# A change to a kernel

A Trainium2 kernel in Tile for eight cores. Each change is traced through the code before it is run; then its result is given, and at the end why.

## The inputs

From the reference program:

~~~python
D_MODEL = 1024
BATCH = 1
SEQ = 2048
DEPTH = 1
N_MIXERS = 2
N_LRU = (DEPTH + N_MIXERS - 1) // N_MIXERS
N_SSD = DEPTH // N_MIXERS
CONV_W = 4
EPS = 1e-6
LRU_WIDTH = D_MODEL
LRU_HEADS = 8
LRU_BLOCK = LRU_WIDTH // LRU_HEADS
LRU_C = 8.0
SSD_D_INNER = 2 * D_MODEL
SSD_HEAD_DIM = 64
SSD_HEADS = SSD_D_INNER // SSD_HEAD_DIM
SSD_GROUPS = 4
SSD_HPG = SSD_HEADS // SSD_GROUPS
SSD_STATE = 128
SSD_CHUNK = 128
SSD_CONV_DIM = SSD_D_INNER + 2 * SSD_GROUPS * SSD_STATE
SSD_IN_DIM = SSD_D_INNER + SSD_CONV_DIM + SSD_HEADS
N_EXPERTS = 16
N_EXPERT_GROUPS = 4
EXPERTS_PER_GROUP = N_EXPERTS // N_EXPERT_GROUPS
TOP_K = 2
D_EXPERT = D_MODEL // 4
kernel_name = "hybrid_rglru_ssd_grouped_moe_adaln"
~~~

The reference program's inputs, by name, type and shape, before any split over the cores:

~~~text
x: bfloat16 [1, 2048, 1024]
c: bfloat16 [1, 1024]
ada_w: bfloat16 [1, 1024, 6144]
ada_b: bfloat16 [1, 6144]
norm1_g: bfloat16 [1, 1024]
norm2_g: bfloat16 [1, 1024]
lru_w_in: bfloat16 [1, 1024, 2048]
lru_conv_w: bfloat16 [1, 4, 1024]
lru_conv_b: bfloat16 [1, 1024]
lru_wa: bfloat16 [1, 8, 128, 128]
lru_ba: bfloat16 [1, 1024]
lru_wx: bfloat16 [1, 8, 128, 128]
lru_bx: bfloat16 [1, 1024]
lru_lambda: bfloat16 [1, 1024]
lru_w_out: bfloat16 [1, 1024, 1024]
ssd_w_in: bfloat16 [0, 1024, 5152]
ssd_conv_w: bfloat16 [0, 4, 3072]
ssd_conv_b: bfloat16 [0, 3072]
ssd_dt_bias: bfloat16 [0, 32]
ssd_a_log: bfloat16 [0, 32]
ssd_d: bfloat16 [0, 32]
ssd_norm_g: bfloat16 [0, 2048]
ssd_w_out: bfloat16 [0, 2048, 1024]
router_w: bfloat16 [1024, 16]
router_b: bfloat16 [16]
moe_w_gate: bfloat16 [1, 16, 1024, 256]
moe_w_up: bfloat16 [1, 16, 1024, 256]
moe_w_down: bfloat16 [1, 16, 256, 1024]
final_norm_g: bfloat16 [1024]
~~~

## The kernel

This version passes the check below. Parts that the changes do not touch are left out, as marked.

~~~python
import math
import concourse.bass as bass
from concourse import mybir
BF = mybir.dt.bfloat16
F32 = mybir.dt.float32
I32 = mybir.dt.int32
AF = mybir.ActivationFunctionType
OP = mybir.AluOpType
AX = mybir.AxisListType
EIGHT = ("core_a", "core_b", "hbm")
GROUPS = [list(range(8))]
EPS = 1e-6
TILES = (6, 14)
BATCHES = ((3,), (2, 2, 2, 1))
def input_shard_spec():
    return {
        "lru_conv_w": (None, None, EIGHT),
        "lru_conv_b": (None, EIGHT),
        "lru_wa": (None, EIGHT, None, None),
        "lru_ba": (None, EIGHT),
        "lru_wx": (None, EIGHT, None, None),
        "lru_bx": (None, EIGHT),
        "lru_lambda": (None, EIGHT),
    }
def kernel(tc, ins, outs):
    nc = tc.nc
    out = outs[0]
    pid = nc.partition_id()
    eid = pid // 2
    half = pid % 2
    V, S, G, T = nc.vector, nc.scalar, nc.gpsimd, nc.tensor
    ET = mybir.EngineType
    with (
        tc.sbuf_pool(name="const", bufs=1) as cp,
        tc.sbuf_pool(name="wts", bufs=1) as wp,
        tc.sbuf_pool(name="big", bufs=1) as bp,
        tc.sbuf_pool(name="small", bufs=2) as sp,
        tc.tile_pool(name="dr", bufs=1, space=bass.MemoryType.DRAM) as dp,
        tc.psum_pool(name="ps", bufs=4) as pp,
        tc.psum_pool(name="pa", bufs=2) as ap_,
        tc.psum_pool(name="pt", bufs=2) as tp,
        tc.manual_schedule(engines={ET.PE, ET.Activation, ET.DVE, ET.Pool, ET.SP}),
    ):
        def bank(name):
            return pp.tile([128, 512], F32, name=name, tag="bank")
        def abank(name):
            return ap_.tile([128, 512], F32, name=name, tag="acc")
        def tbank(name):
            return tp.tile([128, 8, 128], BF, name=name, tag="tbank")
        def gate(dst, src):
            V.tensor_copy(dst, src)
        x = ins["x"][0]
        adaw = ins["ada_w"][0].rearrange("(p k) n -> p k n", p=128)
        v = nc.vector
        mx_pool = tc.sbuf_pool(name="mx", bufs=1)
        mp = mx_pool.__enter__()
        xt = []
        xv = x.rearrange("(h s r i) n -> h s r i n", h=2, s=2, r=8)
        ct = cp.tile([128, 8], BF, name="ct")
        def load_x(h):
            t = bp.tile([128, 1024], BF, name=f"x{h}")
            for s in range(2):
                nc.sync.dma_start(out=t[s * 64 : s * 64 + 64, :], in_=xv[h, s, bass.ds(pid, 1)].rearrange("o i n -> (o i) n"))
            xt.append(t)
        S.preload_act_table_set("natural_log_exp_and_others")
        rowsA = cp.tile([16, 128], BF, name="rowsA")
        rowsB = cp.tile([8, 128], BF, name="rowsB")
        warm = cp.tile([128, 1], F32, name="warm")
        V.memset(warm[:], 0.0)
        ones = cp.tile([128, 128], BF, name="ones")
        V.memset(ones[:], 1.0)
        mhalf = cp.tile([128, 1], F32, name="mhalf")
        V.memset(mhalf[:], -0.5)
        epst = cp.tile([128, 1], F32, name="epst")
        V.memset(epst[:], EPS)
        lnh = cp.tile([128, 1], F32, name="lnh")
        V.memset(lnh[:], math.log(0.5))
        identf = cp.tile([128, 128], F32, name="identf")
        G.memset(identf[:], 1.0)
        G.affine_select(out=identf[:], in_=identf[:], compare_op=OP.is_equal, fill=0.0, base=0, pattern=[[-1, 128]], channel_multiplier=1)
        ident = cp.tile([128, 128], BF, name="ident")
        V.tensor_copy(ident[:], identf[:])
        load_x(0)
        S.dma_start(out=ct[:], in_=ins["c"][0].rearrange("(p k) -> p k", p=128))
        adabA = cp.tile([1, 256], BF, name="adabA")
        S.dma_start(out=adabA[:], in_=ins["ada_b"][:, bass.ds(pid * 256, 256)])
        S.activation(warm[:], warm[:], AF.Exp)
        S.dma_start(out=rowsA[0:8, :], in_=ins["norm1_g"][0].rearrange("(k p) -> k p", p=128))
        S.dma_start(out=rowsA[8:16, :], in_=ins["norm2_g"][0].rearrange("(k p) -> k p", p=128))
        adaA = mp.tile([128, 8, 256], BF, name="adaA", tag="ada")
        nc.sync.dma_start(out=adaA[:], in_=adaw[:, :, bass.ds(pid * 256, 256)])
        load_x(1)
        win = mp.tile([128, 8, 2, 128], BF, name="win", tag="win")
        winv = ins["lru_w_in"][0].rearrange("(k p) (t f) -> p k t f", p=128, t=2)
        for t in (1, 0):
            nc.sync.dma_start(out=win[:, :, t, :], in_=winv[:, :, t, bass.ds(pid * 128, 128)])
        for n, nm in ((0, "lru_conv_w"), (4, "lru_conv_b"), (5, "lru_ba"), (6, "lru_bx"), (7, "lru_lambda")):
            src = ins[nm][0] if n == 0 else ins[nm][:, :]
            (G if n in (4, 5, 6) else nc.sync).dma_start(out=rowsB[n : n + src.shape[0], :], in_=src)
        wax = mp.tile([128, 2, 128], BF, name="wax")
        goff = pid * 256 + 2048 + eid // 2 * 2048
        adab = cp.tile([1, 256], BF, name="adab")
        adabB = cp.tile([1, 256], BF, name="adabB")
        rb = cp.tile([1, 16], BF, name="rb")
        rw = cp.tile([128, 8, 16], BF, name="rw")
        def late_loads():
            nc.sync.dma_start(out=wax[:, 0, :], in_=ins["lru_wa"][0, 0])
            nc.sync.dma_start(out=wax[:, 1, :], in_=ins["lru_wx"][0, 0])
            nc.sync.dma_start(out=adab[:], in_=ins["ada_b"][:, bass.ds(goff, 256)])
            nc.sync.dma_start(out=adabB[:], in_=ins["ada_b"][:, bass.ds(pid * 256 + 3072, 256)])
            nc.sync.dma_start(out=rb[:], in_=ins["router_b"].rearrange("(o e) -> o e", o=1))
            nc.sync.dma_start(out=rw[:], in_=ins["router_w"].rearrange("(k p) e -> p k e", p=128))
        def rstd_from(ss, name):
            ms = sp.tile([128, 1], F32, name=f"ms_{name}", tag="ms")
            V.tensor_scalar(ms[:], ss, 1.0 / 1024, EPS, OP.mult, OP.add)
            r = sp.tile([128, 1], F32, name=f"r_{name}", tag="rstd")
            G.tensor_tensor(r[:], ms[:], mhalf[:], OP.pow)
            return r
        hA = [bp.tile([128, 2, 4096], BF, name=f"hA{h}", tag=f"H{h}") for h in range(2)]
        modA = cp.tile([128, 8, 2], F32, name="modA")
        modB = cp.tile([128, 8, 2], F32, name="modB")
        g12 = cp.tile([128, 2, 1024], BF, name="g12")
        Vall = cp.tile([128, 8, 16], BF, name="Vall")
        yr = [bp.tile([128, 8, 128], BF, name=f"yr{h}") for h in range(2)]
        x1d = dp.tile([2048, 1024], BF, name="x1d")
        meta = cp.tile([128, 16, 10], BF, name="meta")
        def send_in(cc, sems, o, i, **kw):
            r = sems.pop(0)
            inc = cc.remote_dma_broadcast_einops(o, i, remote_sem=r, **kw)
            cc.wait_inc(r, inc, acquire=[o])
        def coll(stream, o, i, **kw):
            send_in(rcc, rsems, o, i, **kw)
        cneg = cp.tile([128, 8], F32, name="cneg")
        cond = cp.tile([128, 8], BF, name="cond")
        S.activation(cneg[:], ct[:], AF.Exp, scale=-1.0)
        V.tensor_scalar(cneg[:], cneg[:], 1.0, None, OP.add)
        V.reciprocal(cneg[:], cneg[:])
        V.tensor_tensor(cond[:], cneg[:], ct[:], OP.mult)
        def mod_cols(w, brow, name):
            mps = bank(f"modp{name}")
            for n in range(2):
                for k in range(8):
                    T.matmul(mps[:, n : n + 1], lhsT=w[:, k, n * 128 : n * 128 + 128], rhs=cond[:, k : k + 1], start=(k == 0), stop=False)
                T.matmul(mps[:, n : n + 1], lhsT=brow[0:1, n * 128 : n * 128 + 128], rhs=ones[0:1, 0:1], start=False, stop=True)
            own = cp.tile([128, 2], F32, name=f"mod_own{name}")
            V.tensor_copy(own[:], mps[:, 0:2])
            return own
        def normed(h):
            junk = sp.tile([128, 1024], BF, name="junk", tag="junk", bufs=1)
            ss = sp.tile([128, 1], F32, name="ss", tag="ss")
            S.activation(junk[:], xt[h][:], AF.Square, accum_out=ss[:])
            r = rstd_from(ss[:], f"n1{h}")
            xn = sp.tile([128, 1024], BF, name="xn", tag="xn")
            V.tensor_scalar(xn[:], xt[h][:], r[:], None, OP.mult)
            return xn
        hn = []
        with tc.collective(replica_groups=GROUPS, shared_outs=[hA[0][:], hA[1][:], modA[:]], sems=5, stream="a") as cc:
            sems = list(cc.sems)
            def gather_x(h, xn, between=None):
                pt = tbank(f"pt{h}")
                for k in range(8):
                    T.transpose(pt[:, k, :], xn[:, k * 128 : (k + 1) * 128], ident[:])
                own = mp.tile([128, 2, 8, 64], BF, name=f"own{h}")
                for q in range(2):
                    V.tensor_copy(own[:, q], pt[:, :, q * 64 : q * 64 + 64])
                    send_in(cc, sems, hA[h][:, q].rearrange("p (r f) -> p r f", r=8), own[:, q].rearrange("p k t -> p (k t)"), repeat="R p f -> S p R f")
                    if between is not None and q == 0:
                        between()
                    hn.append(hA[h][:, q].rearrange("p (r k t) -> p r k t", r=8, k=8))
            xTt = []
            def flip_x(h):
                pt = pp.tile([128, 8, 128], BF, name=f"xT{h}", tag="bank")
                for k in range(8):
                    T.transpose(pt[:, k, :], xt[h][:, k * 128 : (k + 1) * 128], ident[:])
                t = mp.tile([128, 8, 128], BF, name=f"xTt{h}")
                S.copy(t[:], pt[:])
                xTt.append(t)
            xn0 = normed(0)
            flip_x(0)
            def send_mod():
                mA = mod_cols(adaA, adabA, "A")
                send_in(cc, sems, modA[:], mA[:], repeat="R p f -> S p R f")
            gather_x(0, xn0, send_mod)
            late_loads()
            xn1 = normed(1)
            flip_x(1)
            for _ in range(2):
                wp_ = bank("wp_")
                T.matmul(wp_[:], lhsT=win[:, 0, 1, :], rhs=win[:, 0:4, 1, :], start=True, stop=True)
            gather_x(1, xn1)
        mid = tc.collective(replica_groups=GROUPS, shared_outs=[g12[:], modB[:], Vall[:], yr[0][:], yr[1][:], x1d[:, :], meta[:]], sems=11, stream="r")
        rcc = mid.__enter__()
        rsems = list(rcc.sems)
        iota = cp.tile([128, 128], I32, name="iota")
        G.iota(iota[:], pattern=[[1, 128]], base=0, channel_multiplier=0)
        pidx = cp.tile([128, 1], I32, name="pidx")
        G.iota(pidx[:], pattern=[[1, 1]], base=0, channel_multiplier=1)
        qi = cp.tile([128, 16], I32, name="qi")
        G.iota(qi[:], pattern=[[1024, 2], [64, 8]], base=0, channel_multiplier=0)
        thi = cp.tile([128, 8, 4, 17], I32, name="thi")
        G.iota(thi[:], pattern=[[0, 8], [0, 4], [128, 17]], base=0, channel_multiplier=0)
        trif = cp.tile([128, 128], F32, name="trif")
        G.memset(trif[:], 1.0)
        G.affine_select(out=trif[:], in_=trif[:], compare_op=OP.is_ge, fill=0.0, base=0, pattern=[[1, 128]], channel_multiplier=-1)
        ltg = cp.tile([128, 4, 4], F32, name="ltg")
        G.memset(ltg[:], 1.0)
        G.affine_select(out=ltg[:], in_=ltg[:], compare_op=OP.is_gt, fill=0.0, base=0, pattern=[[1, 4], [-1, 4]], channel_multiplier=0)
        condr = mp.tile([128, 8, 128], BF, name="condr")
        G.tensor_copy(condr[:], cond[:, :, None].to_broadcast([128, 8, 128]))
        thr = cp.tile([128, 8, 4, 17], F32, name="thr")
        G.tensor_copy(thr[:], thi[:])
        G.affine_select(out=thr[:, 0:4], in_=thr[:, 0:4], compare_op=OP.is_gt, fill=1e9, base=0, pattern=[[1, 4], [-1, 4], [0, 17]], channel_multiplier=0)
        G.affine_select(out=thr[:, 4:8], in_=thr[:, 4:8], compare_op=OP.is_equal, fill=1e9, base=0, pattern=[[1, 4], [-1, 4], [0, 17]], channel_multiplier=0)
# ... lines 214 to 219 left out
        cols = cp.tile([128, 24], F32, name="cols")
# ... lines 221 to 223 left out
        a1 = cp.tile([128, 8], F32, name="a1")
        V.scalar_tensor_tensor(a1[:], shsc[:, 8:16], 1.0, cols[:, 0:8], OP.add, OP.mult)
        b1 = cp.tile([128, 8], BF, name="b1")
        V.tensor_copy(b1[:], shsc[:, 0:8])
        wins = mp.tile([128, 8, 2, 128], BF, name="wins")
        binc = cp.tile([128, 2], F32, name="binc")
        def scaled_in(t):
            for k in range(8):
                V.tensor_scalar(wins[:, k, t], win[:, k, t], a1[:, k : k + 1], None, OP.mult)
            bps = bank("bps")
            for k in range(8):
                T.matmul(bps[:, 0:1], lhsT=win[:, k, t, :], rhs=b1[:, k : k + 1], start=(k == 0), stop=(k == 7))
            V.tensor_copy(binc[:, t : t + 1], bps[:, 0:1])
        scaled_in(1)
        hba = cp.tile([128, 2], F32, name="hba")
        V.tensor_scalar(hba[:], cols[:, 21:23], 0.5, None, OP.mult)
        lam = cols[:, 23:24]
        ab = cp.tile([128, 1], F32, name="ab")
        S.activation(ab[:], lam, AF.Abs)
        ex = cp.tile([128, 1], F32, name="ex")
        S.activation(ex[:], ab[:], AF.Exp, scale=-1.0)
        lnv = cp.tile([128, 1], F32, name="lnv")
        S.activation(lnv[:], ex[:], AF.Ln, bias=1.0)
        mx = cp.tile([128, 1], F32, name="mx")
        V.tensor_scalar(mx[:], lam, -1.0, 0.0, OP.mult, OP.max)
        c1 = cp.tile([128, 1], F32, name="c1")
        V.tensor_scalar(c1[:], lnv[:], mx[:], -4.0, OP.add, OP.mult)
        c1b = cp.tile([128, 1], F32, name="c1b")
        V.tensor_scalar(c1b[:], c1[:], -2.0**-22, None, OP.add)
        diag = mp.tile([128, 4, 128], BF, name="diag")
        for k in range(4):
            V.tensor_scalar(diag[:, k, :], ident[:], cols[:, 16 + k : 17 + k], None, OP.mult)
        xbr = mp.tile([128, 3 + 2048], BF, name="xbr")
        V.memset(xbr[:, 0:3], 0.0)
        yT = [mp.tile([128, 8, 2, 64], BF, name=f"yT{h}") for h in range(2)]
# ... lines 259 to 261 left out
        def inproj(s, t):
            if t:
                p = tp.tile([128, 512], F32, name="px", tag="tbank")
            else:
                p = pgs[s] = bank("pg")
            for k in range(8):
                T.matmul(p[:], lhsT=wins[:, k, t, :], rhs=hn[s][:, :, k, :], start=(k == 0), stop=(k == 7))
            if t:
                pxs[s] = p
        def pre(s):
            c0 = 3 + s * 512
            V.tensor_scalar(xbr[:, c0 : c0 + 512], pxs[s][:], binc[:, 1:2], None, OP.add)
        def gelu(s):
            gel[s] = mp.tile([128, 512], BF, name="gel", bufs=4)
            S.activation(gel[s][:], pgs[s][:], AF.Gelu_apprx_tanh, bias=binc[:, 0:1])
        def conv(s):
            c0 = s * 512
            pc = bank("pc")
            for k in range(4):
                T.matmul(pc[:], lhsT=diag[:, k, :], rhs=xbr[:, c0 + k : c0 + k + 512], start=(k == 0), stop=(k == 3))
            pcs[s] = pc
        def biased(s):
            pc = pcs[s]
            xbs[s] = mp.tile([128, 512], BF, name="xb", bufs=2)
            V.tensor_scalar(xbs[s][:], pc[:], cols[:, 20:21], None, OP.add)
        def gates(s):
            pr, pi = abank("pr"), abank("pi")
            T.matmul(pr[:], lhsT=wax[:, 0, :], rhs=xbs[s][:], start=True, stop=True)
            T.matmul(pi[:], lhsT=wax[:, 1, :], rhs=xbs[s][:], start=True, stop=True)
            prs[s] = (pr, pi)
        def tanhs(s):
            pr, pi = prs[s]
            trs[s] = mp.tile([128, 512], F32, name="tr", bufs=2)
            ti = mp.tile([128, 512], BF, name="ti", bufs=2)
            S.activation(trs[s][:], pr[:], AF.Tanh, scale=0.5, bias=hba[:, 0:1])
            S.activation(ti[:], pi[:], AF.Tanh, scale=0.5, bias=hba[:, 1:2])
            tis[s] = ti
        def gated(s):
            ti = tis[s]
            ixs[s] = mp.tile([128, 512], BF, name="ix", bufs=2)
            V.scalar_tensor_tensor(ixs[s][:], ti[:], 1.0, xbs[s][:], OP.add, OP.mult)
        def decay(s):
            avs[s] = mp.tile([128, 512], F32, name="av", bufs=2)
            S.activation(avs[s][:], trs[s][:], AF.Exp, scale=c1[:], bias=c1b[:])
        def squared(s):
            ws[s] = mp.tile([128, 512], F32, name="w", bufs=2)
            V.scalar_tensor_tensor(ws[s][:], avs[s][:], 1.0 - 2.0**-23, avs[s][:], OP.min, OP.mult)
        def sqrt(s):
            S.activation(ws[s][:], ws[s][:], AF.Ln, scale=-1.0, bias=1.0)
            sqs[s] = mp.tile([128, 512], BF, name="sq", bufs=2)
            S.activation(sqs[s][:], ws[s][:], AF.Exp, scale=0.5, bias=lnh[:])
        hss = {}
        def bv(s):
            b = mp.tile([128, 512], BF, name="bv", bufs=2)
            V.tensor_tensor(b[:], ixs[s][:], sqs[s][:], OP.mult)
            return b
        def scan(s, b):
            hss[s] = mp.tile([128, 512], BF, name="hs", bufs=2)
            V.tensor_tensor_scan(hss[s][:], avs[s][:], b[:], 0.0 if s == 0 else hss[s - 1][:, 511:512], OP.mult, OP.add)
        def out_gate(s):
            V.tensor_tensor(yT[s // 2][:, :, s % 2, :], hss[s][:].rearrange("p (r t) -> p r t", r=8), gel[s][:].rearrange("p (r t) -> p r t", r=8), OP.mult)
        def recur(s):
            scan(s, bv(s))
            out_gate(s)
        def exchange(h):
            coll("y", yr[h][:], yT[h][:].rearrange("p r s t -> p r (s t)"), rearrange="R p S f -> S p R f")
        def table(name):
            S.preload_act_table_set(name)
        LNEXP, GELU, SILU = "natural_log_exp_and_others", "gelu_apprx_tanh_and_others", "silu_and_others"
# ... lines 331 to 333 left out
        adaG = mp.tile([128, 8, 256], BF, name="adaG", tag="ada")
        adaB = mp.tile([128, 8, 256], BF, name="adaB", tag="win")
        wown = mp.tile([128, 1024], BF, name="wown")
        wov = ins["lru_w_out"][0].rearrange("(k p) n -> p k n", p=128)
        wout = wp.tile([128, 8, 1024], BF, name="wout", tag="W")
        wgu = wp.tile([128, 4, 8, 512], BF, name="wgu")
        wd = wp.tile([128, 4, 2, 1024], BF, name="wd")
        fg = cp.tile([128, 1024], BF, name="fg")
        def load_out(q, src):
            gate(wout[0:1, q * 4, 0:1], src)
            nc.sync.dma_start(out=wout[:, q * 4 : q * 4 + 4], in_=wov[:, q * 4 : q * 4 + 4])
        def load_down(g, src):
            gate(wd[0:1, g, 0, 0:1], src)
            nc.sync.dma_start(out=wd[:, g], in_=ins["moe_w_down"][0, bass.ds(eid + 4 * g, 1)].rearrange("o (k p) d -> p (o k) d", p=128))
        def load_up(g, n, src):
            gate(wgu[0:1, g, 0, n * 256 : n * 256 + 1], src)
            nc.sync.dma_start(out=wgu[:, g, :, n * 256 : n * 256 + 256], in_=ins[("moe_w_gate", "moe_w_up")[n]][0, bass.ds(eid + 4 * g, 1)].rearrange("o (k p) f -> p (o k) f", p=128))
        def fold_g2(g, k, e=V):
            e.tensor_tensor(wd[:, g, k], wd[:, g, k], g12[:, 1, :], OP.mult)
        pre(0)
        first = xbr[0:1, 3:4]
        gate(adaG[0:1, 0, 0:1], first)
        nc.sync.dma_start(out=adaG[:], in_=adaw[:, :, bass.ds(goff, 256)])
        gate(adaB[0:1, 0, 0:1], first)
        nc.sync.dma_start(out=adaB[:], in_=adaw[:, :, bass.ds(pid * 256 + 3072, 256)])
        gate(wown[0:1, 0:1], first)
        nc.sync.dma_start(out=wown[:], in_=ins["lru_w_out"][0, bass.ds(pid * 128, 128), :])
        load_out(0, first)
        load_out(1, first)
        inproj(0, 0)
        gelu(0)
# ... lines 365 to 378 left out
        iotaf = cp.tile([128, 128], F32, name="iotaf")
        V.tensor_copy(iotaf[:], iota[:])
        iotab = cp.tile([128, 128], BF, name="iotab")
        V.tensor_copy(iotab[:], iota[:])
        tri = cp.tile([128, 128], BF, name="tri")
        V.tensor_copy(tri[:], trif[:])
        lt = cp.tile([128, 4, 4, 4], F32, name="lt")
        V.tensor_copy(lt[:], ltg[:, None, :, :].to_broadcast([128, 4, 4, 4]))
        tki_ = cp.tile([128, 2], I32, name="tki_")
        V.tensor_single_scalar(tki_[:, 0:1], pidx[:], 63, OP.bitwise_and)
        V.tensor_single_scalar(tki_[:, 1:2], pidx[:], 6, OP.logical_shift_right)
        tkf = cp.tile([128, 2], F32, name="tkf")
        V.tensor_copy(tkf[:], tki_[:])
        V.tensor_scalar(tkf[:, 1:2], tkf[:, 1:2], 512.0, None, OP.mult)
        tokB = cp.tile([128, 16], F32, name="tokB")
        V.tensor_copy(tokB[:], qi[:])
        V.tensor_scalar(tokB[:], tokB[:], tkf[:, 1:2], None, OP.add)
        p31i = cp.tile([128, 1], I32, name="p31i")
        V.tensor_single_scalar(p31i[:], pidx[:], 31, OP.bitwise_and)
        p31 = cp.tile([128, 1], F32, name="p31")
        V.tensor_copy(p31[:], p31i[:])
        selz = cp.tile([128, 224], BF, name="selz")
        V.memset(selz[:], 0.0)
        V.tensor_scalar(selz[:, 96:128], iotaf[:, 0:32], p31[:], None, OP.is_equal)
        rst0 = cp.tile([128, 4, 16], F32, name="rst0")
        V.memset(rst0[:], 1.0)
        V.memset(rst0[:, :, 0:1], 0.0)
        rst1 = cp.tile([128, 4, 8], F32, name="rst1")
        V.tensor_copy(rst1[:], rst0[:, :, 0:8])
        trim = cp.tile([128, 128], BF, name="trim")
# ... lines 409 to 414 left out
        for k in range(8):
            T.matmul(gps[:, 0:256], lhsT=condr[:, k, :], rhs=adaG[:, k, :], start=(k == 0), stop=False)
        T.matmul(gps[:, 0:256], lhsT=ones[0:1, :], rhs=adab[0:1, :], start=False, stop=True)
        decay(0)
        decay(1)
        squared(0)
        g12o = cp.tile([128, 256], BF, name="g12o")
        V.tensor_copy(g12o[:], gps[:, 0:256])
        coll("m", g12[:].rearrange("p g (r f) -> p (g r) f", r=4), g12o[:], repeat="R p f -> S p R f")
        squared(1)
        load_down(1, avs[0][0:1, 0:1])
# ... lines 426 to 435 left out
        mB = mod_cols(adaB, adabB, "B")
        coll("m", modB[:], mB[:], repeat="R p f -> S p R f")
        load_down(2, mB[0:1, 0:1])
        wt = pp.tile([128, 8, 128], BF, name="wt", tag="bank")
# ... lines 440 to 451 left out
        woT = mp.tile([128, 8, 128], BF, name="woT")
# ... lines 453 to 457 left out
        a2 = cp.tile([128, 8], F32, name="a2")
        V.scalar_tensor_tensor(a2[:], shsc2[:, 8:16], 1.0, cols[:, 8:16], OP.add, OP.mult)
        b2 = cp.tile([128, 8], F32, name="b2")
        V.tensor_copy(b2[:], shsc2[:, 0:8])
        def halves(f, hl):
            V.tensor_copy(hl[:, :, 0, :], f[:])
            V.tensor_tensor(hl[:, :, 1, :], f[:], hl[:, :, 0, :], OP.subtract)
        rwf = cp.tile([128, 8, 16], F32, name="rwf")
        V.tensor_tensor(rwf[:], rw[:], a2[:, :, None].to_broadcast([128, 8, 16]), OP.mult)
        rwbf = mp.tile([128, 8, 16], F32, name="rwbf")
# ... lines 468 to 471 left out
        rwg = cp.tile([128, 8, 16], BF, name="rwg")
        V.tensor_tensor(rwg[:], rwf[:], g1p[:, 0:8, None].to_broadcast([128, 8, 16]), OP.mult)
        gated(3)
        rwh = cp.tile([128, 8, 2, 16], BF, name="rwh")
        halves(rwf, rwh)
        rwb = mp.tile([128, 8, 2, 16], BF, name="rwb")
# ... lines 478 to 484 left out
        vown = cp.tile([128, 16], BF, name="vown")
        V.tensor_copy(vown[:], vps[:, 0:16])
        coll("m", Vall[:], vown[:], repeat="R p f -> S p R f")
        lbp = bank("lbp")
        T.matmul(lbp[:, 0:256], lhsT=ones[:], rhs=rwb[:].rearrange("p k a e -> p (k a e)"), start=True, stop=True)
# ... lines 490 to 499 left out
        lb = cp.tile([128, 16], F32, name="lb")
        V.tensor_reduce(lb[:], lbp[:, 0:272].rearrange("p (k e) -> p e k", e=16), AX.X, OP.add)
        for h in range(2):
            t = cp.tile([128, 16], F32, name=f"xl{h}")
# ... lines 504 to 510 left out
        def residual(h, n):
            if n == 0:
                x1bs[h] = bp.tile([128, 1024], BF, name=f"x1b{h}")
                ss2s[h] = sp.tile([128, 2], F32, name="ss2")
# ... lines 515 to 523 left out
        def add_residual(h, n):
            x1b, po = x1bs[h], pos_[h, n]
            c = slice(n * 512, n * 512 + 512)
            t1 = sp.tile([128, 512], F32, name="t1")
            V.tensor_tensor(t1[:], po[:], g12[:, 0, c], OP.mult)
            V.tensor_tensor(x1b[:, c], t1[:], xt[h][:, c], OP.add)
        def squares(h, n):
            c = slice(n * 512, n * 512 + 512)
            junk = sp.tile([128, 1024], BF, name="junk", tag="junk", bufs=1)
            S.activation(junk[:, c], x1bs[h][:, c], AF.Square, accum_out=ss2s[h][:, n : n + 1])
        def send_rows(h, q):
            coll("r", x1d[h * 1024 + q * 512 : h * 1024 + q * 512 + 512].rearrange("(r i) n -> r i n", r=8), x1bs[h][q * 64 : q * 64 + 64], repeat="R i n -> S R i n")
        mts = {}
        def route(h, fill=()):
            fill = list(fill)
            lp, ss2 = lps[h], ss2s[h]
            ss = sp.tile([128, 1], F32, name="ss", tag="ss")
            V.tensor_reduce(ss[:], ss2[:], AX.X, OP.add)
            r = sp.tile([128, 1], F32, name=f"r_n2{h}", tag="rstd")
            S.activation(r[:], ss[:], AF.Ln, scale=1.0 / 1024, bias=epst[:])
            S.activation(r[:], r[:], AF.Exp, scale=-0.5)
            lg = sp.tile([128, 16], F32, name="lg")
            V.tensor_tensor(lg[:], lp[:, 0:16], xl[h][:], OP.add)
            if fill:
                fold_g2(*fill.pop(0))
            yield 4
            V.scalar_tensor_tensor(lg[:], lg[:], r[:], lb[:], OP.mult, OP.add)
            yield
            nm = sp.tile([128, 1], F32, name="nm")
            V.tensor_reduce(nm[:], lg[:], AX.X, OP.max, negate=True)
            e = sp.tile([128, 4, 4], F32, name="e")
            S.activation(e[:].rearrange("p g e -> p (g e)"), lg[:], AF.Exp, bias=nm[:])
            if fill:
                fold_g2(*fill.pop(0))
            yield 3
            shp = [128, 4, 4, 4]
            gt = sp.tile(shp, F32, name="gt4")
            ge = sp.tile(shp, F32, name="ge4")
# ... lines 562 to 564 left out
            mt = mts[h] = sp.tile([128, 10], BF, name="mt")
# ... lines 566 to 572 left out
            rk = sp.tile([128, 4, 4], F32, name="rk4")
            V.tensor_reduce(rk[:], gt[:], AX.X, OP.add)
            yield
            top = sp.tile([128, 4, 4], F32, name="top")
            V.scalar_tensor_tensor(top[:], rk[:], 1.5, e[:], OP.is_lt, OP.mult)
            yield
            gs = sp.tile([128, 4], F32, name="gs")
            V.tensor_reduce(gs[:], top[:], AX.X, OP.add)
            yield
            gm = sp.tile([128, 1], F32, name="gm")
            V.tensor_reduce(gm[:], gs[:], AX.X, OP.max)
            yield
            eq = sp.tile([128, 4], F32, name="eq")
# ... lines 586 to 588 left out
            cum = sp.tile([128, 4], F32, name="cum")
            V.tensor_tensor_scan(cum[:], ones[:, 0:4], eq[:], 0.0, OP.mult, OP.add)
            yield
            ohf = sp.tile([128, 4], F32, name="ohf")
# ... lines 593 to 597 left out
            g4 = sp.tile([128, 4], F32, name="g4")
            V.tensor_reduce(g4[:], top[:].rearrange("p g e -> p e g"), AX.X, OP.add)
            yield
            V.tensor_scalar(mt[:, 4:8], g4[:], gm[:], None, OP.mult)
            coll("r", meta[:, h * 8 : h * 8 + 8], mt[:], repeat="R p f -> S p R f")
            yield
        def run(*gens):
            todo = [[g, 0] for g in gens]
            while todo:
                for it in list(todo):
                    if it[1]:
                        it[1] -= 1
                        continue
                    r = next(it[0], "end")
                    if r == "end":
                        todo.remove(it)
                    elif isinstance(r, int):
                        it[1] = r
        def chain(*gens):
            for g in gens:
                yield from g
        def folds(*gk):
            for g, k in gk:
                yield 4
                fold_g2(g, k)
# ... lines 623 to 640 left out
        def second_half():
            scan(3, bv3)
            yield
            out_gate(3)
            exchange(1)
            send_rows(0, 0)
            yield
# ... lines 648 to 659 left out
        gate(fg[0:1, 0:1], x1bs[1][0:1, 0:1])
        nc.sync.dma_start(out=fg[:], in_=ins["final_norm_g"].rearrange("(o n) -> o n", o=1).to_broadcast([128, 1024]))
        def rest_of_second():
            yield 3
            add_residual(1, 1)
            squares(1, 1)
            yield 5
            yield from route(1)
        mx_pool.__exit__(None, None, None)
        with tc.sbuf_pool(name="moe", bufs=1) as kp:
            rA = bp.tile([128, 8, 1024], BF, name="rA", tag="H0")
            rB = kp.tile([128, 2, 1024], BF, name="rB")
            recv = [rA[:, j] for j in range(8)] + [rB[:, j] for j in range(2)]
            ogA = bp.tile([128, 8, 1024], BF, name="ogA", tag="H1")
            ogB = wp.tile([128, 8, 1024], BF, name="ogB", tag="W")
            ogC = kp.tile([128, 4, 1024], BF, name="ogC")
            ogs = [[ogA[:, 0:6]], [ogB[:, 0:4], ogB[:, 4:8], ogC[:], ogA[:, 6:8]]]
            tkd = [dp.tile([128, n], I32, name=f"tkd{i}") for i, n in enumerate(TILES)]
            left = cp.tile([128, 16, 4], BF, name="left")
            def sort(ps):
                NT, Q = TILES[ps], (8, 16)[ps]
                NJ = NT // 2
# ... lines 682 to 684 left out
                W = 4 * Q
# ... lines 686 to 690 left out
                inc = kp.tile([128, 4, Q], F32, name=f"inc{ps}")
# ... lines 692 to 694 left out
                cmp = kp.tile([128, R, 4, I1 - I0], F32, name=f"cmp{ps}")
                V.tensor_tensor(cmp[:], inc[:, None, :, Q - 1 : Q].to_broadcast([128, R, 4, I1 - I0]), thr[:, 0:R, :, I0:I1], (OP.is_ge, OP.is_gt)[ps])
                yield
                base = kp.tile([128, R], F32, name=f"base{ps}")
                V.tensor_reduce(base[:], cmp[:].rearrange("p r g i -> p r (g i)"), AX.X, OP.add)
                yield
                rank_ = kp.tile([128, 4, Q], F32, name=f"rank{ps}")
                V.tensor_tensor(rank_[:], cmt, inc[:], OP.add)
                yield
                pm = kp.tile([128, 4, Q], F32, name=f"pm{ps}")
                V.scalar_tensor_tensor(pm[:], base[:, 0:4, None].to_broadcast([128, 4, Q]), 128.0, rank_[:], OP.mult, OP.add)
                yield
                if ps == 0:
                    lim = kp.tile([128, 4], F32, name="lim")
                    lim2 = kp.tile([128, 4], F32, name="lim2")
# ... lines 710 to 712 left out
                    ok = kp.tile([128, 4, Q], F32, name="ok")
                    V.tensor_tensor(ok[:], rank_[:], lim2[:, :, None].to_broadcast([128, 4, Q]), OP.is_le)
                    yield
                    V.tensor_tensor(ok[:], ok[:], oh, OP.mult)
                    yield
                    V.tensor_tensor(pm[:], pm[:], ok[:], OP.mult)
                    yield
                else:
                    V.tensor_tensor(pm[:], pm[:], oh, OP.mult)
                    yield
                pos = kp.tile([128, Q], F32, name=f"pos{ps}")
                V.tensor_reduce(pos[:], pm[:].rearrange("p g q -> p q g"), AX.X, OP.add)
                yield
                posi = kp.tile([128, Q], I32, name=f"posi{ps}")
                V.tensor_scalar(posi[:], pos[:], -1.0, None, OP.add)
                yield
                hl = kp.tile([128, 2, Q], I32, name=f"hl{ps}")
                V.tensor_single_scalar(hl[:, 1], posi[:], 127, OP.bitwise_and)
                yield
                V.tensor_single_scalar(hl[:, 0], posi[:], 7, OP.logical_shift_right)
                yield
                hlb = kp.tile([128, 2, Q], BF, name=f"hlb{ps}")
                V.tensor_copy(hlb[:], hl[:])
                yield
                ahot = kp.tile([128, Q, NT], BF, name=f"ahot{ps}")
                V.tensor_tensor(ahot[:], iotab[:, None, 0:NT].to_broadcast([128, Q, NT]), hlb[:, 0, :, None].to_broadcast([128, Q, NT]), OP.is_equal)
                yield
                val = kp.tile([128, Q, 6], BF, name=f"val{ps}")
                G.tensor_copy(val[:, :, 0:1], m[:, :, bass.ds(4 + eid, 1)])
                G.tensor_copy(val[:, :, 1], tkf[:, 0:1].to_broadcast([128, Q]))
                G.tensor_copy(val[:, :, 2], tokB[:, 0:Q])
                G.tensor_copy(val[:, :, 3:5], m[:, :, 8:10])
                G.memset(val[:, :, 5:6], -4096.0)
                rr = kp.tile([128, Q, NT, 6], BF, name=f"rr{ps}")
                G.tensor_tensor(rr[:], ahot[:, :, :, None].to_broadcast([128, Q, NT, 6]), val[:, :, None, :].to_broadcast([128, Q, NT, 6]), OP.mult)
                bhot = kp.tile([128, Q, 128], BF, name=f"bhot{ps}")
                V.tensor_tensor(bhot[:], iotab[:, None, :].to_broadcast([128, Q, 128]), hlb[:, 1, :, None].to_broadcast([128, Q, 128]), OP.is_equal)
                yield
                yield "srt"
                srt = bank("srt")
                for q in range(Q):
                    T.matmul(srt[:, 0 : NT * 6], lhsT=bhot[:, q, :], rhs=rr[:, q].rearrange("p t v -> p (t v)"), start=(q == 0), stop=(q == Q - 1))
                sv = kp.tile([128, NT, 6], F32, name=f"sv{ps}")
                V.tensor_copy(sv[:].rearrange("p t v -> p (t v)"), srt[:, 0 : NT * 6])
                yield
                me = kp.tile([128, NJ, 6], F32, name=f"me{ps}")
                V.tensor_copy(me[:], sv[:].rearrange("p (j h) v -> p h j v", h=2)[:, bass.ds(half, 1), :, :].rearrange("p o j v -> p (o j) v"))
                yield
                tki = kp.tile([128, NJ], I32, name=f"tki{ps}")
                V.tensor_tensor(tki[:], me[:, :, 1], me[:, :, 2], OP.add)
                yield
                rs = kp.tile([128, NJ], F32, name=f"rs{ps}")
                V.tensor_tensor(rs[:], me[:, :, 3], me[:, :, 4], OP.add)
                yield
                mine = iotab[0:1, 0:NT].rearrange("p (j h) -> p h j", h=2)[:, bass.ds(half, 1), :].rearrange("p o j -> p j o")
                cmg = kp.tile([1, NJ, 3], F32, name=f"cmg{ps}")
                V.tensor_tensor(cmg[:], mine.to_broadcast([1, NJ, 3]), base[0:1, None, 1:4].to_broadcast([1, NJ, 3]), OP.is_ge)
                yield
                nsf = kp.tile([1, NJ], F32, name=f"nsf{ps}")
                V.tensor_reduce(nsf[:], cmg[:], AX.X, OP.add)
                yield
                ns = kp.tile([1, NJ], I32, name=f"ns{ps}")
                V.tensor_copy(ns[:], nsf[:])
                yield
                d = ds[ps] = dict(me=me, tki=tki, rs=rs, ns=ns, sv=sv, x1=x1d[0:1024, :] if ps == 0 else x1d[:, :])
                if ps == 0:
                    d["rest"] = (oh, ok)
            def leftover(d):
                oh, ok = d["rest"]
                V.tensor_tensor(left[:, 0:8].rearrange("p q g -> p g q"), oh, ok[:], OP.subtract)
            def final_index(ps):
                d, NT = ds[ps], TILES[ps]
                tg = kp.tile([128, NT], F32, name=f"tg{ps}")
                V.tensor_reduce(tg[:], d["sv"][:, :, 1:3], AX.X, OP.add)
                tgi = kp.tile([128, NT], I32, name=f"tgi{ps}")
                V.tensor_copy(tgi[:], tg[:])
                nc.sync.dma_start(out=tkd[ps][:], in_=tgi[:])
                d["ts"] = kp.tile([128, NT], I32, name=f"ts{ps}")
                V.scalar_tensor_tensor(d["ts"][:], d["sv"][:, :, 5], 4096.0, tg[:], OP.add, OP.add)
                d["xs"] = []
                t0 = 0
                for b, nr in enumerate(BATCHES[ps]):
                    n = 32 * nr
                    to = kp.tile([128, 1], I32, name=f"to{ps}{b}")
                    nc.sync.dma_start(out=to[0:n], in_=tkd[ps][bass.ds(pid * 16, 16), t0 : t0 + 2 * nr].rearrange("a t -> t a"))
                    t0 += 2 * nr
                    d["xs"].append((n, to))
            def final_rows(ps):
                d = ds[ps]
                for b, (n, to) in enumerate(d["xs"]):
                    t = kp.tile([128, 1024], BF, name=f"xs{ps}{b}")
                    G.indirect_dma_start(out=t[0:n], out_offset=None, in_=d["x1"], in_offset=bass.IndirectOffsetOnAxis(ap=to[0:n], axis=0))
                    d["xs"][b] = t
            todo = [(ps, j) for ps in range(2) for j in range(TILES[ps] // 2)]
            N = len(todo)
            ds, xg, xns, hTs, pts, ats, acts, regs, pgus = {}, {}, {}, {}, {}, {}, {}, {}, {}
            def fetch(i):
                ps, j = todo[i]
                d = ds[ps]
                xg[i] = kp.tile([128, 1024], BF, name="xg", bufs=4)
                G.indirect_dma_start(out=xg[i][:], out_offset=None, in_=d["x1"], in_offset=bass.IndirectOffsetOnAxis(ap=d["tki"][:, j : j + 1], axis=0))
            def norm(i):
                ps, j = todo[i]
                xns[i] = kp.tile([128, 1024], BF, name="xn2", bufs=2)
                V.tensor_scalar(xns[i][:], xg[i][:], ds[ps]["rs"][:, j : j + 1], None, OP.mult)
            def flip(i):
                pts[i] = [tbank("ptv"), tbank("pts")]
                for k in range(8):
                    T.transpose(pts[i][k % 2][:, k // 2, :], xns[i][:, k * 128 : (k + 1) * 128], ident[:])
            def modulate(i):
                hTs[i] = [kp.tile([128, 4, 128], BF, name=f"hT{u}", bufs=2) for u in range(2)]
                for k in range(8):
                    if k % 2 == 0:
                        V.tensor_scalar(hTs[i][0][:, k // 2, :], pts[i][0][:, k // 2, :], a2[:, k : k + 1], b2[:, k : k + 1], OP.mult, OP.add)
                    else:
                        S.activation(hTs[i][1][:, k // 2, :], pts[i][1][:, k // 2, :], AF.Identity, bias=b2[:, k : k + 1], scale=a2[:, k : k + 1])
            def group_of(i):
                ps, j = todo[i]
                regs[i] = T.value_load(ds[ps]["ns"][0:1, j : j + 1], min_val=0, max_val=3)
            def expert(i):
                pgus[i] = bank("pgu")
                for k in range(8):
                    T.matmul(pgus[i][:], lhsT=hTs[i][k % 2][:, k // 2, :], rhs=wgu[:, bass.ds(regs[i], 1), k, :].rearrange("p o f -> p (o f)"), start=(k == 0), stop=(k == 7))
            def swish(i):
                sl = kp.tile([128, 256], BF, name="sl", bufs=2)
                S.activation(sl[:], pgus[i][:, 0:256], AF.Silu)
                return sl
            def glu(i, sl):
                ps, j = todo[i]
                acts[i] = kp.tile([128, 256], BF, name="act", bufs=2)
                V.scalar_tensor_tensor(acts[i][:], sl[:], ds[ps]["me"][:, j, 0:1], pgus[i][:, 256:512], OP.mult, OP.mult)
            def flip_act(i):
                at = pp.tile([128, 8, 128], BF, name="at", tag="bank")
                for k in range(2):
                    T.transpose(at[:, k, :], acts[i][:, k * 128 : (k + 1) * 128], ident[:])
                ats[i] = kp.tile([128, 2, 128], BF, name="aT", bufs=2)
                V.tensor_copy(ats[i][:], at[:, 0:2, :])
            def down(i):
                po = [bank("pd0"), bank("pd1")]
                for m in range(2):
                    for k in range(2):
                        T.matmul(po[m][:], lhsT=ats[i][:, k, :], rhs=wd[:, bass.ds(regs[i], 1), k, m * 512 : m * 512 + 512].rearrange("p o f -> p (o f)"), start=(k == 0), stop=(k == 1))
                return po
            def give(i, po):
                part = kp.tile([128, 1024], BF, name="part", bufs=2)
                V.tensor_copy(part[:, 0:512], po[0][:])
                S.copy(part[:, 512:1024], po[1][:])
                send_in(cc, sems, recv[i], part[:], rearrange="R (S a) f -> S (R a) f")
            def batch_of(i):
                ps, j = todo[i]
                b = 0
                while j >= BATCHES[ps][b]:
                    j -= BATCHES[ps][b]
                    b += 1
                return ps, b, j
            def collect(i):
                ps, b, jj = batch_of(i)
                n = 32 * BATCHES[ps][b]
                last = jj == BATCHES[ps][b] - 1
                d = ds[ps]
                if jj == 0:
                    d["acc"] = [abank(f"acc{m}") for m in range(2)]
                acc = d["acc"]
                for m in range(2):
                    c = slice(m * 512, m * 512 + 512)
                    if jj == 0:
                        T.matmul(acc[m][0:n], lhsT=ident[0:n, 0:n], rhs=d["xs"][b][0:n, c], start=True, stop=False)
                    T.matmul(acc[m][0:n], lhsT=selz[:, 96 - 32 * jj : 96 - 32 * jj + n], rhs=recv[i][:, c], start=False, stop=last)
                return (ps, b, n, acc) if last else None
            def squares2(ps, b, n, acc):
                ss2 = sp.tile([128, 2], F32, name="ss2")
                for m in range(2):
                    junk = sp.tile([128, 1024], BF, name="junk", tag="junk", bufs=1)
                    S.activation(junk[0:n, m * 512 : m * 512 + 512], acc[m][0:n], AF.Square, accum_out=ss2[0:n, m : m + 1])
                return ss2
            def finish(ps, b, n, acc, ss2, tail):
                ss = sp.tile([128, 1], F32, name="ss", tag="ss")
                V.tensor_tensor(ss[0:n], ss2[0:n, 0:1], ss2[0:n, 1:2], OP.add)
                r = sp.tile([128, 1], F32, name="rf", tag="rstd")
                if tail:
                    S.activation(r[0:n], ss[0:n], AF.Ln, scale=1.0 / 1024, bias=epst[0:n])
                    S.activation(r[0:n], r[0:n], AF.Exp, scale=-0.5)
                    return r
                V.tensor_scalar(ss[0:n], ss[0:n], 1.0 / 1024, EPS, OP.mult, OP.add)
                G.tensor_tensor(r[0:n], ss[0:n], mhalf[0:n], OP.pow)
                return r
            def emit(ps, b, n, acc, r):
                o = kp.tile([128, 1024], BF, name="o", bufs=2)
                for m in range(2):
                    c = slice(m * 512, m * 512 + 512)
                    V.scalar_tensor_tensor(o[0:n, c], acc[m][0:n], r[0:n], fg[0:n, c], OP.mult, OP.mult)
                send_in(cc, sems, ogs[ps][b], o[0:n].rearrange_multi_partition("(t a) f -> t a f", a=16), repeat="R t a f -> S (R a) t f")
            def scatter(ps, b):
                t0 = 2 * sum(BATCHES[ps][:b])
                for t in range(2 * BATCHES[ps][b]):
                    i = G.indirect_dma_start(out=out[0], out_offset=bass.IndirectOffsetOnAxis(ap=ds[ps]["ts"][:, t0 + t : t0 + t + 1], axis=0), in_=ogs[ps][b][:, t, :], in_offset=None, oob_is_err=False)
                    tc.declare_no_dep(i.ins, group="out", reason="disjoint rows")
                    tc.add_to_no_dep_group("out", i.ins)
            def until(g, label):
                while next(g, label) != label:
                    pass
            def first_tokens():
                yield from sort(0)
                for i in range(3):
                    fetch(i)
            run(first_tokens(), rest_of_second())
            for q in range(2):
                send_rows(1, q)
            mid.__exit__(None, None, None)
            S.preload_act_table_set("silu_and_others")
            leftover(ds[0])
            for _ in range(9):
                wp_ = bank("wp_")
                T.matmul(wp_[:], lhsT=ident[:], rhs=wd[:, 3, 1, 0:512], start=True, stop=True)
            norm(0)
            flip(0)
            norm(1)
            modulate(0)
            flip(1)
            final_index(0)
            with tc.collective(replica_groups=GROUPS, shared_outs=[rA[:], rB[:], ogA[:], ogB[:], ogC[:]], sems=N + 5, stream="ret") as cc:
                sems = list(cc.sems)
                done, scat, sends = None, [], []
                def warm_pe(n, src):
                    for _ in range(n):
                        wp_ = bank("wp_")
                        T.matmul(wp_[:], lhsT=ident[:], rhs=src, start=True, stop=True)
                second = sort(1)
                for i in range(N + 2):
                    if done is not None:
                        emit(*done)
                        scat.append((i + 2, done[0], done[1]))
                        done = None
                    if i < N:
                        group_of(i)
                        expert(i)
                        if i == 0:
                            modulate(1)
                            V.tensor_copy(left[:, 8:16], meta[:, 8:16, 0:4])
                            until(second, "cps")
                            for _ in range(6):
                                next(second)
                        sl = swish(i)
                    if i == N - 1:
                        table(LNEXP)
                    if i == 2:
                        norm(3)
                    if 1 <= i <= N:
                        flip_act(i - 1)
                    if 1 <= i and i + 1 < N:
                        flip(i + 1)
                        modulate(i + 1)
                    if i < N:
                        if i == 1:
                            until(second, "srt")
                        glu(i, sl)
                    fin = collect(i - 2) if 2 <= i < N else None
                    ss2 = squares2(*fin) if fin else None
                    if 1 <= i <= N:
                        po = down(i - 1)
                        give(i - 1, po)
                    if i >= N:
                        fin = collect(i - 2)
                        ss2 = squares2(*fin) if fin else None
                    if i == 0:
                        norm(2)
                        for _ in range(6):
                            next(second)
                    elif i == 1:
                        until(second, "end")
                        fetch(3)
                        fetch(4)
                        final_index(1)
                    elif i + 2 < N:
                        norm(i + 2)
                    if fin:
                        done = (*fin, finish(*fin, ss2, i >= N))
                    if i >= 2 and i + 3 < N:
                        fetch(i + 3)
                    if i == 0:
                        final_rows(0)
                    if i == 3:
                        final_rows(1)
                    while scat and (scat[0][0] <= i):
                        scatter(*scat.pop(0)[1:])
                emit(*done)
                scat.append((0, done[0], done[1]))
                for _, ps, b in scat:
                    scatter(ps, b)
~~~

## The check

Each version is built for the chip and then run in the instruction-level simulator with its race detector on. The run must end, and the outputs must be finite and agree with the reference within bounds. A version can fail by a data race, a semaphore race, a deadlock, NaN or inf, wrong values, a read of memory that it has not written, or a refusal by the build. The simulator fills memory that was never written with NaN and refuses most reads of bytes that still belong to an earlier tile. Tile gives a tile its slot at its first write; tiles of one tag take their slots in the order in which the code first writes them, while other ready work may be reordered; a deadlock over slots is found when the kernel is built. The race detector takes semaphore waits and drains, with what follows from them, as order. Queue order serves between TensorE's matmuls and transposes, except in the row-tile case below; on another engine it does not order a compute instruction's write after an earlier compute instruction's read, whatever the distance. It also counts as data races, when nothing orders them, two engines on one PSUM bank and 32-partition quadrant, reads included; two matmuls from different row tiles of one tiling mode into one bank and quadrant; and two Pool instructions in which different Q7 cores both read or both write the same 16 partitions, the cores being counted from each operand's start partition. A wait on an engine's compute instruction covers its earlier compute instructions. Most reads of SBUF or PSUM bytes last written under another tensor's name are refused, padding included.

## Change 1, to the kernel above

~~~diff
--- before.py
+++ after.py
@@ -1,5 +1,6 @@
 import math
 import concourse.bass as bass
+from concourse.libnrt import PhysicalAddress, get_dma_mask_from_physical, logical_to_physical_core_id
 from concourse import mybir
 BF = mybir.dt.bfloat16
 F32 = mybir.dt.float32
@@ -896,12 +897,29 @@
                 V.tensor_scalar(ss[0:n], ss[0:n], 1.0 / 1024, EPS, OP.mult, OP.add)
                 G.tensor_tensor(r[0:n], ss[0:n], mhalf[0:n], OP.pow)
                 return r
+            def to_first(sem, og, o, nt):
+                for arm in tc.SwitchCoreId([ET.Pool], n=128):
+                    me = arm.logical % 8
+                    first = arm.logical - me
+                    masks = [get_dma_mask_from_physical(logical_to_physical_core_id(first + r), logical_to_physical_core_id(first)) for r in range(8)]
+                    to = PhysicalAddress.from_phys(logical_to_physical_core_id(first), node_id=0)
+                    for t in range(nt):
+                        cc.remote_dma(
+                            og[me * 16 : me * 16 + 16, t, :],
+                            o[t * 16 : t * 16 + 16, :],
+                            remote_sem=sem,
+                            pid=to.pnc,
+                            routing_id=to.rid,
+                            dma_engine_mask=masks[me],
+                        )
+                    if me == 0:
+                        cc.wait_inc(sem, nt * sum(m.bit_count() for m in masks), acquire=[og])
             def emit(ps, b, n, acc, r):
                 o = kp.tile([128, 1024], BF, name="o", bufs=2)
                 for m in range(2):
                     c = slice(m * 512, m * 512 + 512)
                     V.scalar_tensor_tensor(o[0:n, c], acc[m][0:n], r[0:n], fg[0:n, c], OP.mult, OP.mult)
-                send_in(cc, sems, ogs[ps][b], o[0:n].rearrange_multi_partition("(t a) f -> t a f", a=16), repeat="R t a f -> S (R a) t f")
+                to_first(sems.pop(0), ogs[ps][b], o, n // 16)
             def scatter(ps, b):
                 t0 = 2 * sum(BATCHES[ps][:b])
                 for t in range(2 * BATCHES[ps][b]):
~~~

### Trace

1. The diff, hunk by hunk.
- The import adds `PhysicalAddress`, `get_dma_mask_from_physical` and `logical_to_physical_core_id`.
- `to_first(sem, og, o, nt)` is new. It is a Pool switch over core ids, with `nt` calls of `cc.remote_dma` per arm from `o` into `og`. A `cc.wait_inc` follows only under `if me == 0`.
- `emit` drops `send_in(... repeat="R t a f -> S (R a) t f")` and calls `to_first(sems.pop(0), ogs[ps][b], o, n // 16)`. `scatter` appears only as unchanged context.
- Buffers touched: `o` (bufs=2), and `ogA` (tag H1), `ogB` (tag W) and `ogC` (pool moe). Semaphores touched: one of stream "ret" per emit.

2. Semaphore budget. The collective has `sems=N + 5`, where N = 3 + 7 = 10, so 15. `give` pops one for each of 10 tiles. `emit` runs once per batch: one for ps 0 and four for ps 1, so 5. The total is 15, and the change still pops exactly one per emit.

3. Shapes.
- For ps 0, b 0: n = 96 and nt = 6. `o[t*16 : t*16+16, :]` runs t = 0..5, from rows 0..15 to rows 80..95, each [16, 1024].
- The destination `og[me*16 : me*16+16, t, :]` is [16, 1024]. With og = `ogA[:, 0:6]`, t = 5 is the last legal index.
- For ps 1, n = 64, 64, 64, 32 gives nt = 4, 4, 4, 2, against `ogB[:, 0:4]`, `ogB[:, 4:8]`, `ogC[:]` and `ogA[:, 6:8]`. All fit.
- Source row t*16 + a of rank R lands at partition R*16 + a, column t. That matches the old pattern `S (R a) t f`, so the layout on the receiver is unchanged.

4. Can the wait on the receiver pass early? For ps 0, b 0, the wait asks for nt * sum of mask bits over the eight ranks. Rank r issues nt transfers, each with `masks[r]`, built for r to first. If each participating engine posts one increment, the total at core 0 is exactly that figure, so only full arrival meets it. The Trainium skill's DMA page says that only the full count shows that all data landed, which fits a wait on the sum. How `remote_dma` counts increments on a mask of that size is not printed. Nothing printed contradicts the figure.

5. Can two emits meet one semaphore? Each emit pops its own `sem`, so a later batch's arrivals cannot fill an earlier count. On cores 1..7 the semaphore receives nothing and nothing waits on it, so no hang follows from the missing wait.

6. Is `o` overwritten while a send still reads it? `o` has two slots and five emits, so emit 3 rewrites the slot of emit 1. The sends sit in the traced switch block, with `o` as a named operand, so their reads are visible as accesses to the tile. The build derives the wait before reuse from those accesses. How it tracks reads inside one arm out of several is not printed, so this is left as possible and no fault is claimed.

7. Operand legality. `o` and `og` are both SBUF bf16, and the rows are contiguous 2048-byte runs. Partition moves go through dim 0 on both sides. No PSUM is touched by the sends. `n=128` arms cover logical ids, `me = arm.logical % 8`, and `first` is the group's first core. Whether the builder accepts this switch form is not shown, and no refusal follows from the lines.

8. Who writes `og` before each read, per core? The old send used `repeat="R t a f -> S (R a) t f"`: every rank R wrote to every destination S. Every core's `ogA[:, 0:6]` therefore had all 128 partitions filled before `scatter`. The new transfers name only `to`, the address of `first`. Core 0 gets rows 0..15 from itself up to rows 112..127 from core 7. Cores 1..7 get no bytes at all.

9. Does `scatter` still run on cores 1..7? It is outside any core switch: `for t in range(2 * BATCHES[ps][b])`, then `G.indirect_dma_start(out=out[0], ..., in_=ogs[ps][b][:, t, :], ...)`. The main loop calls it with no test on `pid`: `while scat and (scat[0][0] <= i): scatter(...)`, and the closing `for _, ps, b in scat`. So core 3, for example, issues six indirect writes for ps 0, then 4, 4, 4 and 2 for ps 1, all reading its own og buffers.

10. Could an index of those scatters suppress the reads? The offsets come from `ds[ps]["ts"]`, computed as `sv[..., 5] + 4096.0 + tg`. A filled slot has -4096 in column 5, so its index is a real token row. An empty slot has index 4096 plus, out of bounds for a 2048-row output, and is skipped by `oob_is_err=False`. The index does not depend on `pid`: `sv` and `tg` are full-width on each core, and only `me` uses `half`. So cores 1..7 do have valid rows and read og for them.

11. What do those og bytes hold on core 3?
- `ogA` takes tag H1, whose slot held `hA[1]`, written by the first collective as that tile. No later write under the name `ogA` reaches core 3.
- `ogB` takes tag W, whose slot held `wout`, loaded by `load_out`. It has no write as `ogB` on core 3 either.
- `ogC` is in the moe pool, opened after `mx_pool` closed, and is likewise never written there.

Could being in `shared_outs` count as a write? It names receive buffers for the collective; no printed line stores data there. Could the `acquire=[og]` of `wait_inc` do so? That call is inside `if me == 0`, so its arm never runs on core 3.

12. When is it met? The first `fin` that completes a batch is at i = 4 (`collect(2)`, jj = 2 of 3), which sets `done`. At i = 5 `emit` runs and `scat` receives (7, 0, 0). At i = 7 `scatter(0, 0)` reads `ogA[:, 0, :]`. On core 3 those bytes still belong to the `hA1` tile, and the simulator refuses that read. Even if only core 0's output were compared, the read occurs on the other cores.

13. Ranking. The missing writes on seven cores are met on every schedule, at the first scatter. Wrong or non-finite outputs on those cores would come only after that read. The `o` slot reuse and builder acceptance of the switch remain merely possible. The forecast is a refused read of another tile's bytes in `scatter` on a core other than the first.

Verdict before the run: it reads memory that it has not written, or goes out of bounds (chance of passing: 10 in 100).

### Result

The version read memory that it had not written, or went out of bounds.

~~~text
concourse.bass_interp.WorkerFailure: Worker process crashed during simulation: 2 (exit code 1), 5 (exit code 1), 6 (exit code 1), 7 (exit code 1), 8 (exit code 1)
Worker 2 raised RuntimeError: Attempt to read data for sbuf tensor ogA_949 (id: 178) accessed memory that's potentially conflicting with
- hA1_176 (line 120, id: 27)
(The other workers' errors are in this exception's `raised`, and on stderr.)
~~~

## Trying a fix

Steps 8 to 12 found it: Worker 2 reads ogA_949 (id 178) while the H1 bytes still belong to hA1_176 (id 27). Only the first core receives rows, so only the first core may run `scatter`; `ts` cannot suppress the source reads elsewhere.

~~~diff
--- before.py
+++ after.py
@@ -923,8 +923,10 @@
             def scatter(ps, b):
                 t0 = 2 * sum(BATCHES[ps][:b])
-                for t in range(2 * BATCHES[ps][b]):
-                    i = G.indirect_dma_start(out=out[0], out_offset=bass.IndirectOffsetOnAxis(ap=ds[ps]["ts"][:, t0 + t : t0 + t + 1], axis=0), in_=ogs[ps][b][:, t, :], in_offset=None, oob_is_err=False)
-                    tc.declare_no_dep(i.ins, group="out", reason="disjoint rows")
-                    tc.add_to_no_dep_group("out", i.ins)
+                for arm in tc.SwitchCoreId([ET.Pool], n=128):
+                    if arm.logical % 8 == 0:
+                        for t in range(2 * BATCHES[ps][b]):
+                            i = G.indirect_dma_start(out=out[0], out_offset=bass.IndirectOffsetOnAxis(ap=ds[ps]["ts"][:, t0 + t : t0 + t + 1], axis=0), in_=ogs[ps][b][:, t, :], in_offset=None, oob_is_err=False)
+                            tc.declare_no_dep(i.ins, group="out", reason="disjoint rows")
+                            tc.add_to_no_dep_group("out", i.ins)
             def until(g, label):
                 while next(g, label) != label:
~~~

Every read of `ogs` now runs only on the core that receives the rows, after the join of the sending switch, where the announced count is awaited. The same Pool switch form already built. The risks are the output of cores 1 to 7, which stays unwritten and fails if compared, and the indirect DMAs with their no-dependency group inside arms. The first weighs most. Chance of passing: 50 in 100.

The patched version passed the check.

The run confirms the guard: with `scatter` confined to the first core of each eight, the check passes; nothing was run on a chip. It cures the bad read and keeps the one-receiver send. It gives up the peers' own writes of `out`. The feared failure over unwritten output did not occur, but whether a peer's `out` is shared or left uncompared stays open. The printed code shows no other reader of `ogs`.

## Why change 1 failed

The deciding rule is the check's own: most reads of SBUF or PSUM bytes last written under another tensor's name are refused. The wait gave the peers no cover, since `cc.wait_inc` only declares a count and the join pads their arms up to it without bringing data. The `scatter` lines were safe before because the broadcast filled every core's copy. On a chip, unguarded peers would scatter stale rows into `out`.

The trace in hindsight. The forecast was right; steps 8, 9 and 11 decided it, and step 12's timing recounts correctly.

Step 5 is false in "the semaphore receives nothing and nothing waits on it": a dependent after the join, here `scatter`, waits for the largest announced count, and the join pads the peers' arms up to it. No hang follows, for that reason.

Step 10 is false in "only `me` uses `half`": `mine` uses `half` too. The scatter index still depends on neither.

Steps 4, 6 and 7 left the increment count, the reuse of `o` and the acceptance of the switch open, partly on unprinted builder behaviour. The patched version keeps all of these and passes, which settles the switch for the build and the other two for the simulator only.

To carry over. When a broadcast is narrowed to one receiving core, check every later reader of the receive buffer on the other cores: it must be guarded by a core test, or its bytes must be written there in another way.
